# A change to a kernel

A Trainium2 kernel in Tile. Each change is traced through the code before it is run; then its result is given, and at the end why.

## The inputs

From the reference program:

~~~python
D_MODEL = 1024
BATCH = 1
SEQ = 1024
DEPTH = 2
GRID_W = 64
CTX_LEN = 256
N_MIXERS = 2
EXPAND = 2
D_INNER = EXPAND * D_MODEL
HG_HEAD_DIM = 128
HG_HEADS = D_INNER // HG_HEAD_DIM
HG_CHUNK = 32
N_HG_LAYERS = (DEPTH + 1) // 2
MLA_NOPE_DIM = 128
MLA_ROPE_DIM = 64
MLA_V_DIM = 128
MLA_HEADS = D_INNER // MLA_V_DIM
MLA_Q_RANK = D_MODEL // 4
MLA_KV_RANK = D_MODEL // 8
MLA_SCALE = (MLA_NOPE_DIM + MLA_ROPE_DIM) ** -0.5
N_MLA_LAYERS = DEPTH // 2
ROPE_THETA = 10000.0
ROPE_AXIS_DIM = MLA_ROPE_DIM // 2
Q_BLOCK = 128
NORM_EPS = 1e-6
kernel_name = "hybrid_hgrn2_mla_dit_trunk"
_drawn_inputs = setup_inputs
def setup_inputs(seed: int = 0) -> dict:
    key = jax.random.key(seed)
    ks = jax.random.split(key, 20)
    f32 = jnp.float32
    def w(k, shape, fan_in):
        return jax.random.normal(k, shape, f32) * fan_in ** -0.5
    def gain(k, shape):
        return 1.0 + 0.1 * jax.random.normal(k, shape, f32)
    mla_in = MLA_Q_RANK + MLA_KV_RANK + MLA_ROPE_DIM + D_INNER
    return {
        "x": jax.random.normal(ks[0], (BATCH, SEQ, D_MODEL), f32),
        "c": jax.random.normal(ks[1], (BATCH, D_MODEL), f32),
        "ctx": jax.random.normal(ks[2], (BATCH, CTX_LEN, D_MODEL), f32),
        "c_ctx": jax.random.normal(ks[3], (D_MODEL,), f32),
        "ada_w": w(ks[4], (DEPTH, D_MODEL, 3 * D_MODEL), D_MODEL),
        "ada_b": 0.02 * jax.random.normal(ks[5], (DEPTH, 3 * D_MODEL), f32),
        "norm_pre": gain(ks[6], (DEPTH, D_MODEL)),
        "norm_post": gain(ks[7], (DEPTH, D_MODEL)),
        "hg_w_in": w(ks[8], (N_HG_LAYERS, D_MODEL, 5 * D_INNER), D_MODEL),
        "hg_lb_logits": jax.random.normal(ks[9], (N_HG_LAYERS, 2, D_INNER), f32),
        "hg_o_norm": gain(ks[10], (N_HG_LAYERS, HG_HEAD_DIM)),
        "hg_w_out": w(ks[11], (N_HG_LAYERS, D_INNER, D_MODEL), D_INNER),
        "mla_w_in": w(ks[12], (N_MLA_LAYERS, D_MODEL, mla_in), D_MODEL),
        "mla_qa_norm": gain(ks[13], (N_MLA_LAYERS, MLA_Q_RANK)),
        "mla_w_qb": w(ks[14], (N_MLA_LAYERS, MLA_Q_RANK, MLA_HEADS * (MLA_NOPE_DIM + MLA_ROPE_DIM)), MLA_Q_RANK),
        "mla_kva_norm": gain(ks[15], (N_MLA_LAYERS, MLA_KV_RANK)),
        "mla_w_kvb": w(ks[16], (N_MLA_LAYERS, MLA_KV_RANK, MLA_HEADS * (MLA_NOPE_DIM + MLA_V_DIM)), MLA_KV_RANK),
        "mla_w_out": w(ks[17], (N_MLA_LAYERS, D_INNER, D_MODEL), D_INNER),
    }
def setup_inputs(seed=0):
    import zlib
    import numpy as np
    out = dict(_drawn_inputs(seed))
    spreads = {}
    factors = {'mla_qa_norm': 4.019}
    for name, (base, spread) in spreads.items():
        noise = np.random.default_rng([zlib.crc32(name.encode()), seed]).standard_normal(out[name].shape)
        drawn = base * np.exp(spread * noise) if base else spread * noise
        out[name] = __import__('jax').numpy.asarray(drawn.astype(out[name].dtype))
    for name, factor in factors.items():
        out[name] = (out[name] * factor).astype(out[name].dtype)
    return out
~~~

## The kernel

This version passes the check below. Parts that the changes do not touch are left out, as marked.

~~~python
from contextlib import ExitStack
from itertools import chain
import numpy as np
import concourse.bass as bass
import concourse.tile as tile
from concourse import mybir
F32 = mybir.dt.float32
F32R = mybir.dt.float32r
U8 = mybir.dt.uint8
AF = mybir.ActivationFunctionType
ALU = mybir.AluOpType
AX = mybir.AxisListType
PSUM = bass.MemoryType.PSUM
DRAM = bass.MemoryType.DRAM
P = 128
EPS = 1e-6
ROPE = 64
KVR = 128
QR = 256
def v32(ap):
    return ap.bitcast(F32)
def sub(base, off, dims):
    return bass.AP(
        tensor=base.tensor,
        offset=base.offset + off,
        ap=[list(base.ap[0])] + [list(d) for d in dims],
    )
class Net:
    def __init__(self, ctx, tc, a, dims):
        self.ctx, self.tc, self.nc, self.a = ctx, tc, tc.nc, a
        self.D, self.NH, self.NC, self.NL = dims
        self.KT = self.D // P
        self.NT = self.NC + self.NL
        self.DI = self.NH * P
        self.groups = [
            (g, min(4, self.NT - g)) for g in range(0, self.NT, 4)
        ]
        self.uid = 0
        self.qgs = [(b, min(4, self.NL - b)) for b in range(0, self.NL, 4)]
    def t(self, pool, shape, dt, tag, **kw):
        self.uid += 1
        return pool.tile(shape, dt, tag=tag, name=f"{tag}_{self.uid}", **kw)
# ... lines 43 to 56 left out
    def col(self, name):
        off, shape = VEC[name]
        n = int(np.prod(shape))
        v = self.vec[:, off : off + n]
        return v
    def rsq(self, pool, ss, n, width):
        nc = self.nc
        m = self.t(pool, [P, width], F32, "rsq_m")
        nc.gpsimd.tensor_scalar(m, ss, 1.0 / n, EPS, ALU.mult, ALU.add)
        nc.gpsimd.tensor_tensor(m, m, self.nhalf[:, :width], ALU.pow)
        return m
# ... lines 68 to 83 left out
    def silu_rows(self, pool, tmp):
        nc, t, D = self.nc, self.t, self.D
        rows = []
        for s, name in enumerate(("c_ctx", "c")):
            c = t(tmp, [P, D], F32, "ada")
            nc.sync.dma_start(c, self.a[name].unsqueeze(0).broadcast_to([P, D]))
            r = t(pool, [P, D], F32, f"silu{s}")
            nc.scalar.activation(r, c, AF.Sigmoid)
            nc.vector.tensor_tensor(r, r, c, ALU.mult)
            rows.append(r)
        return rows
    def load_mask(self):
        nc = self.nc
        for lev in range(7):
            raw = self.t(self.wpool, [P, P], F32, "raw")
            nc.sync.dma_start(raw, self.a["mask"][:, lev])
            nc.vector.tensor_copy(self.mask[:, lev], raw)
    def ada_tile(self, pool, wtag, rows, layer, n, streams):
        nc, t = self.nc, self.t
        w = t(pool, [P, self.D], F32, wtag)
        nc.sync.dma_start(w, self.a["ada_wT"][layer, n * P : (n + 1) * P, :])
        for i, s in enumerate(streams):
            dst = w if i == len(streams) - 1 else t(self.wpool, [P, self.D], F32, "raw")
            nc.vector.scalar_tensor_tensor(
                dst, w, 1.0, rows[s], ALU.mult, ALU.mult,
                accum_out=self.mod[:, layer, s, n : n + 1],
            )
    def ada_fix(self, layer, part, s):
        nc, KT = self.nc, self.KT
        v = lambda name: self.col(name).rearrange("p (l n) -> p l n", l=2)[:, layer]
        m = self.mod[:, layer, s, part * KT : (part + 1) * KT]
        nc.vector.tensor_add(m, m, v("ada_b")[:, part * KT : (part + 1) * KT])
        if part == 1:
            nc.vector.scalar_tensor_tensor(
                self.gain[:, layer, s], m, 1.0, v("norm_pre"), ALU.add, ALU.mult
            )
        if part == 2:
            nc.vector.tensor_mul(m, m, v("norm_post"))
    def ada_load(self, pool, k):
        for part in range(2):
            w = self.t(pool, [P, self.KT, P], F32, "adap" if (part, k) in ADA_PE else "ada")
            if (part, k) in ADA_PE:
                src = self.a["ada_nat"][part, k]
            else:
                n = part * self.KT + k
                src = self.a["ada_wT"][0, n * P : (n + 1) * P, :].rearrange("p (k c) -> p k c", c=P)
            self.nc.sync.dma_start(w, src)
            self.adas[part, k] = w
    def ada_first(self, pool, pp, ptag, rows, part, k):
# ... lines 133 to 141 left out
        else:
            src = self.mod[:, 0, :, n]
            w2 = w.rearrange("p k c -> p (k c)")
            for s in range(2):
                nc.vector.scalar_tensor_tensor(
                    w2 if s else t(pool, [P, D], F32, "adaj"), w2, 1.0, rows[s], ALU.mult, ALU.mult,
                    accum_out=self.mod[:, 0, s, n : n + 1],
                )
# ... lines 150 to 154 left out
    def silu_cols(self, pool):
        nc, t, KT = self.nc, self.t, self.KT
        cv = self.col("cvec").rearrange("p (s k) -> p k s", s=2)
        sg = t(pool, [P, KT, 2], F32, "csig")
        self.csil = t(pool, [P, KT, 2], F32, "csil")
        nc.scalar.activation(sg, cv, AF.Sigmoid)
        nc.vector.tensor_mul(self.csil, cv, sg)
        self.adas = {}
        self.bias1 = t(pool, [P, 2 * KT], F32, "bias1")
        nc.gpsimd.tensor_copy(self.bias1[:, :KT], self.col("ada_b")[:, :KT])
        nc.gpsimd.tensor_scalar(self.bias1[:, KT:], self.col("ada_b")[:, KT : 2 * KT], 1.0, None, ALU.add)
    def gate_row(self, pool, pp, ptag, out, layer, s, tag="dg", eng=None):
        nc, KT = self.nc, self.KT
        for h in range(0, KT, 4):
            n = min(4, KT - h)
            ps = self.t(pp, [P, 512], F32, ptag)
            for j in range(n):
                dg = self.t(pool, [P, P], F32, tag)
                c = 2 * KT + h + j
                (eng or nc.vector).tensor_scalar(
                    dg, self.ident, self.mod[:, layer, s, c : c + 1], None, ALU.mult
                )
                nc.tensor.matmul(ps[:, j * P : (j + 1) * P], self.ones, dg, start=True, stop=True)
            nc.scalar.copy(out[:, h * P : (h + n) * P], ps[:, : n * P])
            yield
    def stream(self, tok):
        return 0 if tok < self.NC else 1
    def split(self, hi, lo, src, scale=None, eng=None):
        nc = self.nc
        if scale is not None:
            nc.scalar.activation(hi, src, AF.Copy, scale=scale)
            nc.vector.scalar_tensor_tensor(lo, src, scale, v32(hi), ALU.mult, ALU.subtract)
            return
        nc.scalar.copy(hi, src)
        (eng or nc.vector).tensor_tensor(lo, src, v32(hi), ALU.subtract)
    def hidden_stats(self, pool, g, xs, jtag="sqj", act=False, jpool=None):
        nc, t = self.nc, self.t
        t0, n = g
        ss = t(pool, [P, n], F32, "ss")
        for j in range(n):
            junk = t(jpool or pool, [P, self.D], F32, jtag)
            nc.scalar.activation(junk, xs[j], AF.Square, accum_out=ss[:, j : j + 1])
        r = self.rsq(pool, ss, self.D, n)
        for j in range(n):
            if act:
                nc.scalar.activation(xs[j], xs[j], AF.Copy, scale=r[:, j : j + 1])
            else:
                nc.vector.tensor_scalar(xs[j], xs[j], r[:, j : j + 1], None, ALU.mult)
    def hidden_k(self, pool, pp, ptag, layer, g, xs, hh, hl, k, tag="h32", act=None):
        nc, t = self.nc, self.t
        t0, n = g
        ps = t(pp, [P, 512], F32, ptag)
        for j in range(n):
            nc.tensor.transpose(
                ps[:, j * P : (j + 1) * P], xs[j][:, k * P : (k + 1) * P], self.ident
            )
        h32 = t(pool, [P, 512], F32, tag)
        j = 0
        while j < n:
            s = self.stream(t0 + j)
            e = j
            while e < n and self.stream(t0 + e) == s:
                e += 1
            nc.scalar.activation(
                h32[:, j * P : e * P], ps[:, j * P : e * P], AF.Identity,
                bias=self.mod[:, layer, s, k : k + 1],
                scale=self.gain[:, layer, s, k : k + 1],
            )
            j = e
        sl = slice(t0 * P, (t0 + n) * P)
        (nc.scalar.copy if act else nc.vector.tensor_copy)(hh[:, k, sl], h32[:, : n * P])
        nc.vector.tensor_tensor(hl[:, k, sl], h32[:, : n * P], v32(hh[:, k, sl]), ALU.subtract)
    def hidden(self, pool, pp, ptag, layer, g, xs, hh, hl, tag="h32", jtag="sqj", act=False, jpool=None):
        self.hidden_stats(pool, g, xs, jtag, act, jpool)
        for k in range(self.KT):
            self.hidden_k(pool, pp, ptag, layer, g, xs, hh, hl, k, tag, act)
    def mm3(self, ps, lh, ll, rh, rl, first, last):
        mm = self.nc.tensor.matmul
        mm(ps, lh, rh, start=first, stop=False)
        mm(ps, ll, rh, start=False, stop=False)
        mm(ps, lh, rl, start=False, stop=last)
    def pair(self, pool, shape, tag):
        lo = self.t(pool, shape, F32R, tag + "l")
        hi = self.t(pool, shape, F32R, tag + "h")
        return hi, lo
    def split_part(self, hi, lo, src, k):
        n = min(self.KT - k, max(1, self.KT // 2))
        sl = slice(k, k + n)
        raw = self.t(self.wpool, [P, n, P], F32, "raw")
        self.nc.sync.dma_start(raw, src[:, sl])
        self.split(hi[:, sl], lo[:, sl], raw)
    def load_split(self, pool, src, shape, tag, raws=None, eng=None):
        nc = self.nc
        hi, lo = self.pair(pool, shape, tag)
        step = max(1, 1024 // int(np.prod(shape[2:])))
        for k in range(0, shape[1], step):
            sl = slice(k, min(k + step, shape[1]))
            raw = self.t(raws or self.wpool, [P, sl.stop - k] + shape[2:], F32, "raw")
            nc.sync.dma_start(raw, src[:, sl])
            self.split(hi[:, sl], lo[:, sl], raw, eng=eng)
        return hi, lo
    def gates(self, h, m, ps, G, st, pool):
        nc, t = self.nc, self.t
        lb, om = self.lbs[:, 0], self.lbs[:, 1]
        half = G // 2
        if m == 0:
            q = st["q"] = t(pool, [P, G], F32, "q")
            nc.scalar.activation(q, ps, AF.Sigmoid)
            nc.vector.tensor_tensor(q, q, ps, ALU.mult)
            st["T"] = t(pool, [P, 2, G], F32, "T0")
            st["K"] = t(pool, [P, 2, G], F32, "K")
            st["QX"] = t(pool, [P, G], F32, "QX")
            st["QY"] = t(pool, [P, G], F32, f"QY{G}")
        else:
            d = m - 1
            T, K = st["T"], st["K"]
            even, odd = ((st["QY"], st["QX"]), (st["QX"], st["QY"]))[d]
            nc.scalar.activation(T[:, d], ps, AF.Sigmoid)
            fo = (0, [[2, half], [G + 1, 2]])
            bo = (G, [[2, half], [1 - G, 2]])
            kk = sub(K[:], *(fo, bo)[d])
            nc.scalar.activation(kk, ps.rearrange("p (a b) -> p a b", b=2), AF.Sigmoid, scale=-1.0)
            nc.vector.tensor_scalar(
                T[:, d], T[:, d], om[:, d, h : h + 1], lb[:, d, h : h + 1], ALU.mult, ALU.add
            )
            two = lambda x: x.rearrange("p (a b) -> p a b", b=2)
            for par, dst in ((0, even), (1, odd)):
                pick = lambda x: two(x)[:, :, par]
                nc.vector.scalar_tensor_tensor(
                    pick(dst[:]), pick(T[:, d]), om[:, d, h : h + 1], pick(st["q"][:]), ALU.mult, ALU.mult
                )
            if d == 0:
                kd = st["kd"] = t(pool, [P, G], F32, "kd")
                nc.vector.tensor_scalar(two(kd[:]), kk, om[:, d, h : h + 1], None, ALU.mult)
            else:
                kd = st["kd"]
                nc.vector.scalar_tensor_tensor(
                    two(kd[:]), kk, om[:, d, h : h + 1], two(kd[:]), ALU.mult, ALU.add
                )
    def products(self, pp, st, G, lhs, rhs, lev):
        nc, t = self.nc, self.t
        n = G // P
        ps = t(pp, [P, 512], F32, "lv")
        for c in range(n):
            sl = slice(c * P, (c + 1) * P)
            nc.tensor.matmul(ps[:, sl], lhs[:, sl], rhs[:, sl], start=True, stop=True)
        A = st["A"]
        p3 = ps[:, :G].rearrange("p (c t) -> p c t", t=P)
        if lev < 0:
            nc.scalar.copy(A, p3)
        elif lev == 6:
            nc.scalar.copy(A[:64, :, 64:], p3[:64, :, 64:])
            nc.scalar.copy(A[64:, :, :64], p3[64:, :, :64])
        else:
            nc.vector.copy_predicated(
                A, self.mask[:, lev].unsqueeze(1).broadcast_to([P, n, P]), p3
            )
    def levels(self, pool, pp, st, G):
        nc, t = self.nc, self.t
        n = G // P
        st["A"] = t(pool, [P, n, P], F32, f"A{n}")
        self.products(pp, st, G, st["kd"], st["q"], -1)
        XK, YK = st["K"][:, 0], st["K"][:, 1]
        XQ, YQ = st["QX"][:], st["QY"][:]
        T = st["T"]
        for lev in range(7):
            B = 1 << lev
            L = G // B
            self.products(pp, st, G, XK, XQ, lev)
            NK = t(pool, [P, G], F32, "KX") if lev < 6 else st["K"][:, 0]
            NQ = t(pool, [P, G], F32, f"QF{G}" if lev == 6 else "QX")
# ... lines 326 to 353 left out
            T = T2
            XK, XQ = NK[:] if lev < 6 else NK, NQ[:]
        st["KF"], st["KB"], st["QF"], st["QB"], st["T7"] = XK, YK, XQ, YQ, T
    def states(self, pool, pp, st, g, V, US):
        nc, t = self.nc, self.t
        c0, n = g
        NC, NT = self.NC, self.NT
# ... lines 361 to 374 left out
    def recur(self, sts, US):
        nc = self.nc
        NC, NT = self.NC, self.NT
# ... lines 378 to 392 left out
    def readout(self, h, pool, pp, st, g, V, Z, US, prev, yT):
# ... lines 394 to 396 left out
        for j in range(n):
# ... lines 398 to 403 left out
            for i, (l, r) in enumerate(ops):
                nc.tensor.matmul(o[:, sl], l, r, start=i == 0, stop=i == len(ops) - 1)
        ss = t(pool, [P, 4], F32, "oss")
        for j in range(n):
            junk = t(pool, [P, P], F32, "ojunk")
            nc.scalar.activation(
                junk, o[:, j * P : (j + 1) * P], AF.Square, accum_out=ss[:, j : j + 1]
            )
        r = self.rsq(pool, ss[:, :n], P, n)
        for j in range(n):
            nc.vector.scalar_tensor_tensor(
# ... lines 415 to 422 left out
        nc.sync.dma_start(yT[h][:, c0 * P : (c0 + n) * P], y[:, : n * P])
    def load_qfb(self, wpool, h):
        return [
            self.load_split(wpool, self.a["w_qfb"][h, :, m], [P, self.KT, P], "w", eng=self.nc.gpsimd)
            for m in range(3)
        ]
    def feed(self, pss, wq, g, hh, hl, k):
        sl = slice(g[0] * P, (g[0] + g[1]) * P)
        for ps, (wh, wl) in zip(pss, wq):
            self.mm3(ps, wh[:, k], wl[:, k], hh[:, k, sl], hl[:, k, sl], k == 0, k == self.KT - 1)
    def hgrn(self, pool, wpool, pp, hh, hl, yT, wq0, ps0, side, late):
        nc, t, KT, a = self.nc, self.t, self.KT, self.a
        for h in range(self.NH):
            wq = wq0 if h == 0 else self.load_qfb(wpool, h)
            sts = []
            for c0, n in self.groups:
                G = n * P
# ... lines 440 to 456 left out
            wv = [
                self.load_split(wpool, a["w_vz"][h, :, k : k + kh], [P, kh, 2 * P], "w", eng=nc.gpsimd)
                for k in range(0, KT, kh)
            ]
            V = t(pool, [P, self.NT, P], F32, "V")
            Z = t(pool, [P, self.NT, P], F32, "Z")
# ... lines 463 to 472 left out
                nc.vector.tensor_tensor(Z[:, c : c + m], Z[:, c : c + m], ps[:, :m, P:], ALU.mult)
            US = t(pool, [P, 2, self.NT, P], F32, "US")
            for g, st in zip(self.groups, sts):
                self.states(pool, pp, st, g, V, US)
            prev = self.recur(sts, US)
            for g, st in zip(self.groups, sts):
                self.readout(h, pool, pp, st, g, V, Z, US, prev, yT)
            side(h)
    def op_load(self, ypool, w, yT, k, tiles, keep=None, raws=None):
        nc, t, D = self.nc, self.t, self.D
        if keep is None:
            W = self.load_split(self.wpool, w[k], [P, 2, D // 2], "w", raws)
        elif k in keep:
            W = keep[k]
        else:
            own = len(keep) > W_BUFS["wl"]
            W = keep[k] = self.load_split(
                keep["pool"] if own else self.wpool, w[k], [P, 2, D // 2], f"kw{k}" if own else "w", raws
            )
        o, m = tiles[0] * P, len(tiles)
        lo = t(ypool, [P, m * P], F32R, "pyl")
        hi = t(ypool, [P, m * P], F32R, "pyh")
        yr = t(ypool, [P, m * P], F32, "pyr")
        nc.sync.dma_start(yr, yT[k][:, o : o + m * P])
        self.split(hi, lo, yr)
        return [x.rearrange("p a b -> p (a b)") for x in W] + [hi, lo]
    def op_mm(self, acc, ld, j, k, first=None, last=None):
        wh, wl, hi, lo = ld
        N = min(self.D, 512)
        first, last = k == 0 if first is None else first, k == self.NH - 1 if last is None else last
        sl = slice(j * P, (j + 1) * P)
        for b, ps in enumerate(acc):
            bl = slice(b * N, (b + 1) * N)
            self.mm3(ps[:, :N], hi[:, sl], lo[:, sl], wh[:, bl], wl[:, bl], first, last)
    def op_run(self, groups, load, accs, done):
        NH = self.NH
        live = {}
        acc = {}
        last = NH * len(groups) + max(len(g) for g in groups)
        for s in range(last):
            q0 = s // NH
            if q0 < len(groups):
                live[s] = load(groups[q0], s % NH)
            for q in range(max(0, q0 - 1), min(len(groups), q0 + 1)):
                g = groups[q]
                for j in reversed(range(len(g))):
                    k = s - NH * q - j
                    if not 0 <= k < NH:
                        continue
                    if k == 0:
                        acc[q, j] = accs(q, j)
                    self.op_mm(acc[q, j], live[s - j], j, k)
                    if k == NH - 1:
                        done(g[j], acc[q, j], g, j == len(g) - 1)
            live.pop(s - 4, None)
    def post(self, pool, pss, x, gate, eng):
        nc, t = self.nc, self.t
        nb = len(pss)
        N = min(self.D, 512)
        ss = t(pool, [P, 4], F32, "pss")
        for b, ps in enumerate(pss):
            junk = t(pool, [P, 512], F32, "pjunk")
            nc.scalar.activation(junk[:, :N], ps[:, :N], AF.Square, accum_out=ss[:, b : b + 1])
        if nb == 2:
            nc.gpsimd.tensor_tensor(ss[:, 2:3], ss[:, 0:1], ss[:, 1:2], ALU.add)
            s = ss[:, 2:3]
        else:
            s = ss[:, 0:1]
        r = self.rsq(pool, s, self.D, 1)
        for b, ps in enumerate(pss):
            bl = slice(b * N, (b + 1) * N)
            y = t(pool, [P, 512], F32, "py")
            nc.vector.scalar_tensor_tensor(y[:, :N], ps[:, :N], r[:, 0:1], gate[:, bl], ALU.mult, ALU.mult)
            eng.tensor_tensor(x[:, bl], x[:, bl], y[:, :N], ALU.add)
    def mla_in(self, pool, pp, kp, a, hh, hl, st):
        nc, t, KT, NC, NT = self.nc, self.t, self.KT, self.NC, self.NT
        wa = [
            self.load_split(kp if k else self.wpool, a["w_a"][:, k : k + 2], [P, 2, 448], "wa" if k else "w")
            for k in range(0, KT, 2)
        ]
        kg, qg = self.col("kva_norm"), self.col("qa_norm")
        for c in range(NT):
            lat = c >= NC
            n = 448 if lat else 192
            sl = slice(c * P, (c + 1) * P)
            ps = t(pp, [P, 512], F32, ("g", "gr")[c % 2])
            for k in range(KT):
                wh, wl = (x[:, k % 2, :n] for x in wa[k // 2])
                self.mm3(ps[:, :n], hh[:, k, sl], hl[:, k, sl], wh, wl, k == 0, k == KT - 1)
            ss = t(pool, [P, 2], F32, "mss")
            junk = t(pool, [P, QR], F32, "t2")
            nc.scalar.activation(junk[:, :KVR], ps[:, :KVR], AF.Square, accum_out=ss[:, 0:1])
            r = self.rsq(pool, ss[:, 0:1], KVR, 1)
            kn = t(pool, [P, KVR + 2 * ROPE], F32, "kn")
            nc.vector.tensor_scalar(kn[:, :KVR], ps[:, :KVR], r, None, ALU.mult)
            nc.vector.tensor_copy(st["vh"][:, c], kn[:, :KVR])
            nc.vector.tensor_tensor(st["vl"][:, c], kn[:, :KVR], v32(st["vh"][:, c]), ALU.subtract)
            kp2 = kn[:, KVR:].rearrange("p (a b) -> p a b", a=2)
            if lat:
                tb = self.rope[:, c - NC]
                x = ps[:, KVR : KVR + ROPE]
                xs = sub(x, ROPE // 2, [[-(ROPE // 2), 2], [1, ROPE // 2]])
                u = t(pool, [P, ROPE], F32, "ku")
                w = t(pool, [P, ROPE], F32, "kw")
                hf = ROPE // 2
                two = lambda v: v.rearrange("p (a b) -> p a b", a=2)
                nc.vector.tensor_tensor(two(u), two(x), tb[:, :1].broadcast_to([P, 2, hf]), ALU.mult)
                nc.vector.tensor_tensor(two(w), xs, tb[:, 1:], ALU.mult)
                nc.vector.tensor_tensor(kp2[:, 0], u, w, ALU.add)
            else:
                nc.vector.tensor_copy(kp2[:, 0], ps[:, KVR : KVR + ROPE])
            nc.vector.tensor_copy(kp2[:, 1], kp2[:, 0])
            tp = t(pp, [P, 512], F32, "tp")
            nc.tensor.transpose(tp[:, :P], kn[:, :KVR], self.ident)
            nc.tensor.transpose(tp[:, P : 2 * P], kn[:, KVR:], self.ident)
            k32 = t(pool, [P, P], F32, "k32")
            nc.scalar.activation(k32, tp[:, :P], AF.Copy, scale=kg)
            self.split(st["kh"][:, sl], st["kl"][:, sl], k32)
            nc.scalar.copy(st["kr"][:, sl], tp[:, P : 2 * P])
            nc.vector.tensor_tensor(
                st["kr"][64:, sl], tp[64:, P : 2 * P], v32(st["kr"][64:, sl]), ALU.subtract
            )
            if lat:
                j = c - NC
                nc.scalar.activation(junk, ps[:, 192:448], AF.Square, accum_out=ss[:, 1:2])
                r = self.rsq(pool, ss[:, 1:2], QR, 1)
                qn = t(pool, [P, QR], F32, "qn")
                nc.vector.tensor_scalar(qn, ps[:, 192:448], r, None, ALU.mult)
                q32 = t(pool, [P, 2, P], F32, "q32")
                for k in range(2):
                    nc.tensor.transpose(tp[:, (2 + k) * P : (3 + k) * P], qn[:, k * P : (k + 1) * P], self.ident)
                    nc.scalar.activation(q32[:, k], tp[:, (2 + k) * P : (3 + k) * P], AF.Copy, scale=qg[:, k : k + 1])
                js = slice(j * P, (j + 1) * P)
                self.split(st["qh"][:, :, js], st["ql"][:, :, js], q32)
    def mla_rope(self, pool, zpool, pp, kp, a, st, qrD):
        nc, t, NL, NH = self.nc, self.t, self.NL, self.NH
        W = NH * ROPE
        N = min(512, W)
        nh = N // ROPE
        hf = ROPE // 2
        wr = {
            (k, b): self.load_split(kp, a["w_rope"][:, k : k + 1, b * N : (b + 1) * N], [P, 1, N], "wa")
            for b in range(W // N) for k in range(2)
        }
        for b in range(W // N):
            for j in range(NL):
                js = slice(j * P, (j + 1) * P)
                ps = t(pp, [P, 512], F32, ("g", "gr")[j % 2])
                for k in range(2):
                    wh, wl = wr[k, b]
                    self.mm3(ps[:, :N], st["qh"][:, k, js], st["ql"][:, k, js], wh[:, 0], wl[:, 0], k == 0, k == 1)
                u = t(zpool, [P, 512], F32, "zst")
                w = t(pool, [P, 512], F32, "t3")
                tb = self.rope[:, j]
                h4 = lambda x: x[:, :N].rearrange("p (h a r) -> p h a r", a=2, r=hf)
# ... lines 628 to 634 left out
                yield
    def mla_z(self, pool, wpool, pp, ptag, a, hh, hl, zT):
        nc, t, KT, NC, NL = self.nc, self.t, self.KT, self.NC, self.NL
        lead = min(3, self.NH)
# ... lines 639 to 642 left out
        for h, b in order:
            if h not in wz:
                wz[h] = self.load_split(wpool, a["w_z"][h], [P, KT, P], "w")
            wh, wl = wz[h]
            n = min(4, NL - b) * P
# ... lines 648 to 656 left out
    def attn_prep(self, pool, pp, a, st, qrD, zT, h, box):
        nc, t, NL = self.nc, self.t, self.NL
        LQ = NL * P
# ... lines 660 to 680 left out
        if h % 2 == 0:
# ... lines 682 to 685 left out
            for b, n in self.qgs:
# ... lines 687 to 698 left out
                yield
        qah = t(self.wpool, [P, LQ], F32R, "wl")
        qal = t(self.wpool, [P, LQ], F32R, "wh")
        for b, n in self.qgs:
            sl = slice(b * P, (b + n) * P)
# ... lines 704 to 709 left out
    def attn_scores(self, pool, pp, st, box, i, prs):
        nc, t, NT = self.nc, self.t, self.NT
        mm = nc.tensor.matmul
        LK = NT * P
# ... lines 714 to 754 left out
    def attn_values(self, pool, pp, st, box, u, prs, yT):
        nc, t, NT = self.nc, self.t, self.NT
        tiles = [i for i in (2 * u, 2 * u + 1) if i < self.NH * self.NL]
        h, b = divmod(tiles[0], self.NL)
        n = len(tiles)
        N = n * P
# ... lines 761 to 798 left out
    def attend(self, pool, pp, a, st, qrD, zT, yT, box, tail):
        NL, NH = self.NL, self.NH
        n = NH * NL
        self.pv = self.t(pp, [P, 2, 2 * P], F32, "pv")
        prs = {}
        steps = []
        for h in range(1, NH):
            t0 = NL * (h - 1) + 3 + AT_LAG
            g = self.attn_prep(pool, pp, a, st, qrD, zT, h, box)
            gap = min(0.9, (NL - 4 - AT_LAG) / 5)
            steps += [(t0 + (e + (PREP_LATE if e > 1 and h % 2 == 0 else 0)) * gap, g) for e in range(6)]
        nb = -(-self.NT * P // 512)
        for i in range(n):
            g = self.attn_scores(pool, pp, st, box, i, prs)
            steps += [(i + b / nb, g) for b in range(nb)]
            steps += [(i + (nb - 1) / nb + EXP_AT[min(b, 2)], g) for b in range(nb)]
            steps += [(i + NORM_AT, g)]
        np_ = -(-self.NT // 2)
        for u in range(-(-n // 2)):
            g = self.attn_values(pool, pp, st, box, u, prs, yT)
            steps += [(2 * u + 2 + AT_LAG + e * 2 / np_, g) for e in range(np_ + PV_LAG + 2)]
        steps += [(n + TAIL_AT + TAIL_GAP * k, tail) for k in range(NH)]
        steps = sorted(enumerate(steps), key=lambda x: (x[1][0], x[0]))
        for _, (_, g) in steps:
            next(g, None)
VEC = {}
def vec_layout(D, NH):
    KT = D // P
    off = 0
    VEC.clear()
    for name, shape in (
        ("ada_b", (2, 3 * KT)),
        ("norm_pre", (2, KT)),
        ("norm_post", (2, KT)),
        ("lb", (2, NH)),
        ("o_norm", (1,)),
        ("qa_norm", (QR // P,)),
        ("kva_norm", (1,)),
        ("cvec", (2, KT)),
    ):
        VEC[name] = (off, shape)
        off += int(np.prod(shape))
    return off
def body(tc, a, out, dims):
    D, NH, NC, NL = dims
    NT = NC + NL
    with ExitStack() as ctx:
        net = Net(ctx, tc, a, dims)
        nc, t = net.nc, net.t
        cpool = ctx.enter_context(tc.tile_pool(name="cpool", bufs=1, reuse_waits="tile"))
        dpool = ctx.enter_context(tc.tile_pool(name="dpool", bufs=1, space=DRAM))
        net.consts(cpool)
        yT0 = [t(dpool, [P, NT * P], F32, f"yT0_{h}") for h in range(NH)]
        x1 = t(dpool, [NL * P, D], F32, "x1")
        qrD = t(dpool, [NL, P, NH * ROPE], F32, "qrD")
        zT = [t(dpool, [P, NL * P], F32, f"zT_{h}") for h in range(NH)]
        yT1 = [t(dpool, [P, NL * P], F32, f"yT1_{h}") for h in range(NH)]
        def load_x(x, tk):
            src = a["ctx"][tk * P : (tk + 1) * P] if tk < NC else a["x"][(tk - NC) * P : (tk - NC + 1) * P]
            nc.sync.dma_start(x, src)
        TP = lambda st_, name, bufs, **kw: st_.enter_context(
            tc.tile_pool(name=name, bufs=bufs, reuse_waits="tile", **kw)
        )
        wpool = Bufs(TP(ctx, "wpool", 1), W_BUFS)
        net.wpool = wpool
        hctx = ExitStack()
        hpool = TP(hctx, "hpool", 1)
        hshape = [P, net.KT, NT * P]
        hh, hl = t(hpool, hshape, F32R, "hh"), t(hpool, hshape, F32R, "hl")
        rctx = ExitStack()
        rpool = TP(rctx, "rpool", 1, side="right")
        gctx, p2 = ExitStack(), ExitStack()
        ga = TP(gctx, "hga", 2, space=PSUM)
        pp = Split(ga, {"g", "lv"}, TP(p2, "hgb", 2, space=PSUM))
        with ExitStack() as c1:
            pool = Bufs(TP(c1, "start", 1), START_BUFS)
            net.silu_cols(pool)
            g0, g1, rest = net.groups[0], net.groups[1:2], net.groups[2:]
            AH = min(5, net.KT)
            net.ada_load(pool, 0)
            rows = net.silu_rows(rpool, pool)
            xs = [t(pool, [P, D], F32, "x") for _ in range(g0[1])]
            for j, x in enumerate(xs):
                load_x(x, j)
            net.ada_load(pool, 1)
            net.bounds(pool)
            net.hidden_stats(pool, g0, xs)
            wq0 = [net.pair(wpool, [P, net.KT, P], "w") for m in range(3)]
            def part(i):
                for m, (hi, lo) in enumerate(wq0):
                    net.split_part(hi, lo, a["w_qfb"][0, :, m], i)
            part(0)
            for k in range(2, AH):
                net.ada_load(pool, k)
            if net.KT > 1:
                part(net.KT // 2)
            ps0 = [[t(pp, [P, 512], F32, tag)[:, : g0[1] * P] for tag in ("g", "g", "o")]]
            xb = []
            for k in range(net.KT):
                if k + AH < net.KT:
                    net.ada_load(pool, k + AH)
                elif k + AH == net.KT:
                    for g in g1:
                        for j in range(g[1]):
                            xb.append(t(pool, [P, D], F32, ("ada", "adap")[j % 2]))
                            load_x(xb[-1], g[0] + j)
                for part in (1, 0):
                    net.ada_first(pool, pp, "lv", rows, part, k)
                net.hidden_k(pool, pp, "tp", 0, g0, xs, hh, hl, k, act=True)
                net.feed(ps0[0], wq0, g0, hh, hl, k)
                if k == max(0, net.KT - 3):
                    for g in g1:
                        net.hidden_stats(pool, g, xb, act=True)
            net.load_mask()
            for g in g1:
                ps0.append([t(pp, [P, 512], F32, "o")[:, : g[1] * P]])
                for k in range(net.KT):
                    net.hidden_k(pool, pp, "tp", 0, g, xb, hh, hl, k)
                    net.feed(ps0[1], wq0, g, hh, hl, k)
        todo = [(0, 2 * net.KT + k, (0, 1)) for k in range(net.KT)]
        todo += [(1, k, (0, 1)) for k in range(2 * net.KT)]
        todo += [(1, 2 * net.KT + k, (1,)) for k in range(net.KT)]
        yctx = ExitStack()
        with ExitStack() as c2:
            pool = Bufs(TP(c2, "hg", 1), HG_BUFS)
            share = -(-len(todo) // max(1, NH - 2))
            gates, rowgen = [], iter(())
            def side(h):
                nonlocal rowgen
                for layer, n, streams in todo[h * share : (h + 1) * share]:
                    net.ada_tile(wpool, "raw", rows, layer, n, streams)
                if gates:
                    next(rowgen, None)
                elif (h + 1) * share >= len(todo):
                    for layer, part, s in ((0, 2, 0), (0, 2, 1), (1, 0, 0), (1, 0, 1), (1, 1, 0), (1, 1, 1), (1, 2, 1)):
                        net.ada_fix(layer, part, s)
                    rctx.close()
                    gpool = TP(yctx, "gate", 1, side="right")
                    for s in range(2):
                        gates.append(t(gpool, [P, D], F32, f"gate{s}"))
                    rowgen = chain(*(net.gate_row(pool, pp, "tp", gates[s], 0, s, "ojunk", nc.gpsimd) for s in range(2)))
            def late():
                for g in rest:
                    x2 = t(pool, [P, g[1], D], F32, "US")
                    xs = [x2[:, j] for j in range(g[1])]
                    for j, x in enumerate(xs):
                        load_x(x, g[0] + j)
                    net.hidden(pool, pp, "tp", 0, g, xs, hh, hl, "ev", "raw", True, wpool)
            net.hgrn(pool, wpool, pp, hh, hl, yT0, wq0, ps0, side, late)
            for _ in rowgen:
                pass
            opg = [[0, 1]] + [list(range(i, min(i + 3, NT))) for i in range(2, NT, 3)]
            carve = Carve([t(hpool, hshape, F32R, tag) for tag in ("hh", "hl")])
            acc0 = [[t(ga, [P, 512], F32, tag) for _ in range(-(-D // 512))] for tag in ("g", "lv")]
            for k in range(NH):
# ... lines 954 to 959 left out
        with ExitStack() as c3:
# ... lines 961 to 965 left out
            def settle():
                for g, xs in hid:
                    net.hidden(pool, ga, "g", 1, (g[0], len(g)), xs, hh, hl, act=True)
                hid.clear()
            lead = min(PRE, NH - 3)
            def load(g, k):
                nonlocal hh, hl
                pre = g == opg[1] and k < lead
                if g == opg[1] and k == lead + 2:
                    hh, hl = t(hpool, hshape, F32R, "hh"), t(hpool, hshape, F32R, "hl")
                    settle()
                return net.op_load(carve if pre else pyp, a["w_o"], yT0, k, g, raws=None if pre else pyp)
            def done(tk, pss, g, end):
                x = t(pool, [P, D], F32, "x")
                load_x(x, tk)
                net.post(pool, pss, x, gates[net.stream(tk)], nc.gpsimd)
                if tk >= NC:
                    nc.sync.dma_start(x1[(tk - NC) * P : (tk - NC + 1) * P], x)
                xs.append(x)
                if end:
                    hid.append((g, list(xs)))
                    xs.clear()
                    if g != opg[0]:
                        settle()
            def accs(q, j):
                src, tag = ((ob, "ab"), (ob, "ac"), (ga, "lv"))[j]
                return [t(src, [P, 512], F32, tag) for _ in range(-(-D // 512))]
            for j in range(2):
                done(j, acc0[j], opg[0], j == 1)
            net.op_run(opg[1:], load, accs, done)
            zs = net.mla_z(zpool, wpool, ga, "lv", a, hh, hl, zT)
            for _ in range(Z_FIRST):
                next(zs, None)
# ... lines 999 to 1009 left out
            "qh": t(kpool, [P, 2, NL * P], F32R, "qh"),
            "ql": t(kpool, [P, 2, NL * P], F32R, "ql"),
        }
        with ExitStack() as c4:
            pool = wp = Bufs(TP(c4, "mi", 1), MI_BUFS)
            pp = Split(ga, {"g"}, TP(c4, "mip", 2, space=PSUM))
            net.rope = t(wp, [P, NL, 3, ROPE // 2], F32, "rope")
            nc.sync.dma_start(net.rope, a["rope"])
            net.mla_in(pool, pp, wp, a, hh, hl, st)
            for _ in range(Z_MID):
                next(zs, None)
            for _ in net.mla_rope(pool, zpool, pp, wp, a, st, qrD):
                next(zs, None)
        actx = ExitStack()
        early = Bufs(TP(actx, "ae", 1, side="right"), AT_BUFS)
        ep = Bufs(TP(actx, "aep", 1, space=PSUM, side="right"), AT_PSUM)
        box = {}
        units = NH * -(-NL // 4) - Z_MID - Z_FIRST - NL * max(1, NH * ROPE // 512)
        for _ in range(max(0, units - Z_LAST)):
            next(zs, None)
        for _ in net.attn_prep(early, ep, a, st, qrD, zT, 0, box):
            pass
        for _ in zs:
            pass
        gctx.close()
        zctx.close()
        hctx.close()
        sctx = ExitStack()
        sp = TP(sctx, "atp", 4, space=PSUM)
        nb = -(-D // 512)
        accs = lambda pool, tag, m: [[t(pool, [P, 512], F32, tag) for _ in range(nb)] for _ in range(m)]
        mg = [[0, 1], [2, 3], [4, 5]] + [[j] for j in range(6, NL)]
        head = []
        def lead():
            head.extend(accs(sp, "s", 2))
            for k in range(K_LEAD if NH > K_LEAD else NH // 2):
                ld = net.op_load(mo, a["w_mo"], yT1, k, mg[0])
                for j in range(2):
                    net.op_mm(head[j], ld, j, k, k == 0, False)
                yield
        with ExitStack() as c5:
            pool = Split(early, EARLY, Bufs(TP(c5, "at", 1), AT_BUFS))
            pp = Split(ep, EARLY, sp)
            with tc.manual_schedule(engines=AT_ORDER):
                net.attend(pool, pp, a, st, qrD, zT, yT1, box, lead())
        actx.close()
        kctx.close()
        with ExitStack() as c6:
            kw = TP(c6, "kw", 1)
            raws = TP(c6, "raws", RAW_MO)
            ys = Bufs(TP(c6, "ys", 1), YS_BUFS)
            pool = Bufs(TP(c6, "po2", 1), PO_BUFS)
            ob = TP(c6, "ob2", 4, space=PSUM)
            gate = t(pool, [P, D], F32, "gate")
            for _ in net.gate_row(pool, ob, "acc", gate, 1, 1):
                pass
            keep = {"pool": kw}
            def done(g, acc):
                for tk, pss in zip(g, acc):
                    x = t(raws, [P, D], F32, "raw")
                    nc.sync.dma_start(x, x1[tk * P : (tk + 1) * P])
                    net.post(pool, pss, x, gate, nc.vector)
                    nc.sync.dma_start(out[tk * P : (tk + 1) * P], x)
            k0 = K_LEAD if NH > K_LEAD else NH // 2
            ks = list(range(k0, NH)) + list(range(k0))
            for i, g in enumerate(mg):
                acc = accs(*((sp, "s") if i % 2 == 0 else (ob, "acc")), len(g)) if i else head
                run = ks if i else ks[: NH - k0]
                for k in run:
                    outer = len(keep) <= W_BUFS["wl"]
                    ld = net.op_load(ys if i else mo, a["w_mo"], yT1, k, g, keep, None if outer else raws)
                    for j in range(len(g)):
                        net.op_mm(acc[j], ld, j, k, i > 0 and k == run[0], k == run[-1])
                done(g, acc)
        octx.close()
        sctx.close()
ADA_PE = {(0, 0), (1, 0), (1, 1), (1, 2), (1, 4), (1, 5), (1, 7)}
START_BUFS = {"ada": 6, "adap": 4, "adaj": 1, "x": 4, "sqj": 1, "h32": 2, "rsq_m": 2, "ss": 2}
PY_BUFS = {"raw": 4, "pyl": 4, "pyh": 4, "pyr": 3}
PO_BUFS = {"x": 5, "h32": 2, "py": 2, "pjunk": 1, "sqj": 1, "dg": 2, "rsq_m": 2, "ss": 2, "pss": 2}
PRE = 3
K_LEAD = 8
PREP_LATE = 0.5
TWIN = lambda nc: nc.gpsimd.tensor_copy
RAW_MO = 4
YS_BUFS = {"pyr": 6, "pyl": 4, "pyh": 4}
TAIL_AT = 0.2
TAIL_GAP = 0.45
W_BUFS = {"wl": 4, "wh": 4, "raw": 2}
MI_BUFS = {"wal": 3, "wah": 3, "t2": 1, "t3": 1, "kn": 2, "rsq_m": 2, "mss": 2, "ku": 1, "kw": 1}
AT_BUFS = {
    "qr": 1, "wk": 2, "qrh0": 2, "qrl0": 2, "qrh1": 2, "qrl1": 2, "pr": 7, "ph": 4, "pl": 4,
    "mx": 4, "sm": 4, "nm": 4, "rs": 4, "wvh": 2, "wvl": 2, "ya": 2, "oh": 2, "ol": 2,
}
Z_FIRST = 3
Z_MID = 4
Z_LAST = 5
EARLY = {"wk", "qr", "za0", "wv32", "wvh", "wvl", "wqh", "wql", "qrh0", "qrl0", "pt", "pv"}
AT_PSUM = {"s": 4, "pt": 3, "pv": 1}
G_TAG = "pt"
EXP_AT = (0.1, 0.25, 0.4)
NORM_ACT = (0, 2)
AT_PRIO = 60
EXP_PRIO = 0
NORM_AT = 1.0
SCALE = -float((128 + ROPE) ** -0.5)
AT_ORDER = {mybir.EngineType.PE}
AT_LAG = 1.0
PV_LAG = 2
HG_BUFS = {
    "q": 2, "K": 2, "KX": 2, "QX": 3, "QF512": 2, "QY512": 2, "A4": 2, "ev": 2,
    "rsq_m": 2, "oss": 2, "T7": 6, "ss": 1,
}
class Split:
    def __init__(self, first, tags, second):
        self.first, self.tags, self.second = first, tags, second
    def tile(self, shape, dt, tag, name, **kw):
        return (self.first if tag in self.tags else self.second).tile(shape, dt, tag=tag, name=name, **kw)
class Carve:
    def __init__(self, tiles):
        self.free = [x.rearrange("p a b -> p (a b)") for x in tiles]
    def tile(self, shape, dt, tag, name, **kw):
        n = int(np.prod(shape[1:]))
        i = 0 if self.free[0].shape[1] >= n else 1
        x, self.free[i] = self.free[i][:, :n], self.free[i][:, n:]
        return v32(x) if dt == F32 else x
class Bufs:
    def __init__(self, pool, bufs):
        self.pool, self.bufs = pool, bufs
    def tile(self, shape, dt, tag, name, **kw):
        return self.pool.tile(shape, dt, tag=tag, name=name, bufs=self.bufs.get(tag, 1), **kw)
def layouts(x, c, ctx, c_ctx, ada_w, ada_b, norm_pre, norm_post, hg_w_in, hg_lb_logits,
            hg_o_norm, hg_w_out, mla_w_in, mla_qa_norm, mla_w_qb, mla_kva_norm, mla_w_kvb,
            mla_w_out, grid_w=64, theta=10000.0):
    D = x.shape[-1]
    NL, NC = x.shape[1] // P, ctx.shape[1] // P
    KT = D // P
    DI = hg_w_out.shape[1]
    NH = DI // P
    f = np.float32
    cc = np.ascontiguousarray
    vec_layout(D, NH)
    cols = lambda v: np.asarray(v).reshape(-1, P).T
    vec = np.concatenate(
        [cols(v) for v in (ada_b, norm_pre, norm_post, hg_lb_logits[0], hg_o_norm, mla_qa_norm, mla_kva_norm, c_ctx, c)],
        axis=1,
    )
    W5 = hg_w_in[0].reshape(KT, P, 5, NH, P)
    w_qfb = W5[:, :, [0, 2, 3]].transpose(3, 1, 2, 0, 4)
    w_vz = W5[:, :, [1, 4]].transpose(3, 1, 0, 2, 4).reshape(NH, P, KT, 2 * P)
    wi = mla_w_in[0].reshape(KT, P, -1)
    order = [slice(QR, QR + KVR), slice(QR + KVR, QR + KVR + ROPE), slice(0, QR)]
    w_a = np.concatenate([wi[:, :, o] for o in order], axis=-1).transpose(1, 0, 2)
    w_z = wi[:, :, QR + KVR + ROPE :].reshape(KT, P, NH, P).transpose(2, 1, 0, 3)
    qb = mla_w_qb[0].reshape(2, P, NH, P + ROPE)
    w_rope = qb[..., P:].transpose(1, 0, 2, 3).reshape(P, 2, NH * ROPE)
    w_qn = qb[..., :P].reshape(QR, NH, P).transpose(1, 2, 0)
    kvb = mla_w_kvb[0].reshape(KVR, NH, 2 * P)
    w_abs = np.concatenate(
        [w_qn, kvb[..., :P].transpose(1, 2, 0), kvb[..., P:].transpose(1, 0, 2)], axis=-1
    )
    s = np.arange(P)
    mask = np.zeros((P, 7, P), f)
    for l in range(7):
        B = 1 << l
        mask[:, l] = (s[:, None] // (2 * B) == s[None] // (2 * B)) & (s[:, None] // B != s[None] // B)
    n = np.arange(NL * P)
# ... lines 1177 to 1182 left out
    ins = dict(
        x=x[0], c=np.asarray(c).reshape(-1), ctx=ctx[0], c_ctx=c_ctx, ada_wT=ada_w.transpose(0, 2, 1),
        ada_nat=ada_w[0][:, : 2 * D].reshape(KT, P, 2, KT, P).transpose(2, 3, 1, 0, 4), vec=vec,
        ident=np.eye(P, dtype=f), mask=mask, rope=rope, w_qfb=w_qfb, w_vz=w_vz,
        w_o=hg_w_out[0].reshape(NH, P, 2, D // 2), w_a=w_a, w_z=w_z, w_rope=w_rope, w_abs=w_abs,
        w_mo=mla_w_out[0].reshape(NH, P, 2, D // 2),
    )
    return {k: cc(v) for k, v in ins.items()}, (D, NH, NC, NL)
def kernel(**inputs):
# ... lines 1192 to 1195 left out
    a = {
        k: nc.dram_tensor(f"in_{k}", v.shape, mybir.dt.from_np(v.dtype), kind="ExternalInput").ap()
        for k, v in ins.items()
    }
    D, NH, NC, NL = dims
    out = nc.dram_tensor("out", (NL * P, D), F32, kind="ExternalOutput").ap()
# ... lines 1202 to 1206 left out
~~~

## The check

Each version is built for the chip and then run in the instruction-level simulator with its race detector on. The run must end, and the outputs must be finite and agree with the reference within bounds. A version can fail by a data race, a semaphore race, a deadlock, NaN or inf, wrong values, a read of memory that it has not written, or a refusal by the build. The simulator fills memory that was never written with NaN and refuses most reads of bytes that still belong to an earlier tile. Tile gives a tile its slot at its first write; tiles of one tag take their slots in the order in which the code first writes them, while other ready work may be reordered; a deadlock over slots is found when the kernel is built.

## Change 1, to the kernel above

~~~diff
--- before.py
+++ after.py
@@ -547,7 +547,7 @@
     def mla_in(self, pool, pp, kp, a, hh, hl, st):
         nc, t, KT, NC, NT = self.nc, self.t, self.KT, self.NC, self.NT
         wa = [
-            self.load_split(kp if k else self.wpool, a["w_a"][:, k : k + 2], [P, 2, 448], "wa" if k else "w")
+            self.load_split(kp if k else self.wpool, a["w_a"][:, k : k + 2], [P, 2, 448], "wa" if k > 2 else "w")
             for k in range(0, KT, 2)
         ]
         kg, qg = self.col("kva_norm"), self.col("qa_norm")
@@ -1096,7 +1096,7 @@
 TAIL_AT = 0.2
 TAIL_GAP = 0.45
 W_BUFS = {"wl": 4, "wh": 4, "raw": 2}
-MI_BUFS = {"wal": 3, "wah": 3, "t2": 1, "t3": 1, "kn": 2, "rsq_m": 2, "mss": 2, "ku": 1, "kw": 1}
+MI_BUFS = {"wal": 2, "wah": 2, "t2": 1, "t3": 1, "kn": 2, "rsq_m": 2, "mss": 2, "ku": 1, "kw": 1}
 AT_BUFS = {
     "qr": 1, "wk": 2, "qrh0": 2, "qrl0": 2, "qrh1": 2, "qrl1": 2, "pr": 7, "ph": 4, "pl": 4,
     "mx": 4, "sm": 4, "nm": 4, "rs": 4, "wvh": 2, "wvl": 2, "ya": 2, "oh": 2, "ol": 2,
~~~

### Trace

1. Hunks, in order.
 - `mla_in`: for KT = 8 the loop gives k = 0, 2, 4, 6. The tag of k = 2 becomes "w" (tiles "wl", "wh") while its pool stays `kp`, the "mi" pool; k = 4 and 6 keep "wa", k = 0 keeps `wpool` "w". Shape [P, 2, 448].
 - `MI_BUFS`: "wal" and "wah" drop from 3 slots to 2. "wl" and "wh" are absent there, so `self.bufs.get(tag, 1)` gives one slot each.

2. Does the k = 2 pair collide with `wpool`'s "wl"/"wh"? The pool is chosen by `kp if k else self.wpool`, so it lives in "mi". Its one slot per tag is asked for once in `mla_in`. `mla_rope` asks `kp` only for "wa". No second claimant appears in the printed lines.

3. Space: three slots of 2·448·4 = 3584 bytes per half before; two plus one afterwards, for each of hi and lo. The wr tiles are [P, 1, 512], 2048 bytes, and fit under 3584. The sum is unchanged.

4. Values in `mla_in`: `wa[k // 2]` indexes a list by position. Each pair is still written by `split(hi[:, sl], lo[:, sl], raw)` before its matmuls. All four pairs live until c = NT-1 = 9, in 1 + 1 + 2 slots. `mla_in` itself can run.

5. Who else used the third "wa" slot? `mla_rope` builds `wr` by `for b in range(W // N) for k in range(2)`, with W = 16·64 = 1024 and N = 512: four pairs, in order (0,0), (1,0), (0,1), (1,1) as (k, b). All four loads precede the first matmul in the code.
 - Two slots: (0,0) and (1,0) take those of w_a k = 4 and 6 after `mla_in`'s last matmul.
 - (0,1) must wait until (0,0) is released, whose last reader is the b = 0, j = 7 matmul. (1,1) waits likewise for (1,0).
 - With three slots, (0,1) had a slot at once and only (1,1) waited.

6. Is that wait harmless, since b = 0 needs only the first two pairs? The matmuls `wr[k, b]` with b = 0 indeed do. But each load first fills a `raw`: step = 1024 // 512 = 2, so one raw tile per pair, in `self.wpool`, where `W_BUFS` gives "raw" 2 slots. Raw for (0,1) and (1,1) can be filled by DMA, but neither can be released until its split has written hi and lo. Both raw slots are therefore held until the end of b = 0. Before the change one raw slot was held and the other kept circulating.

7. Does anything within b = 0 need a raw tile? After each j comes `yield`, then `next(zs, None)`, one step of `mla_z`. A new head runs `wz[h] = self.load_split(wpool, a["w_z"][h], [P, KT, P], "w")`, which needs one raw ([P, 8, 128], step 8). `Z_FIRST` + `Z_MID` = 7 of 32 units run earlier, two units per head; eight units follow during b = 0. Fifteen units cover at least eight heads, and `wpool` has only four "wl" slots, so several heads must be loaded inside this stretch, by first-write order behind the two stuck raws. The exact `order` is in left-out lines.

8. Could b = 0 finish ahead of those z steps by reordering? Its PSUM tags "g" and "gr" have two slots each, so j = 7 needs j = 5's bank freed, hence j = 5's vector work. That work writes `u = t(zpool, [P, 512], F32, "zst")`. The tile comes from `zpool`, the pool handed over for the z work; if `mla_z` stages its result under the same tag, j = 5's u must be first written after the z stagings of the units before it. Lines 648 to 656 that would show this are left out; the pool and tag name support it without proving it.

9. The cycle, by that reading: z staging waits for the z matmul, that for wz's split, that for a raw slot, that for the split of (0,1), that for the release of wr (0,0), that for the j = 7 matmul, that for the bank of j = 5, that for u, that for the z staging. Reordering cannot break it, because each link is a data need, a wait for a slot whose holders are still in use, or a first-write order within one tag.

10. Other places: the rope result's `t3` tile has its own single slot and is read and released within its j. Operands keep dtype F32R and engine, and no new access reads unwritten bytes.

11. Weighing: values and space hold. The single fault found is the loss of the third "wa" slot, which locks both raw slots while z loads inside b = 0 need them. The forecast is a slot deadlock found at the build, with the doubt resting on the unseen z staging and head order.

Verdict before the run: it deadlocks (chance of passing: 27 in 100).

### Result

The version deadlocked.

~~~text
DeadlockException: Deadlock detected!
Tile raw_3835_21480 (needed by I-21481, InstDMACopy from kernel.py::253) is waiting for a slot of tag 'raw' of pool 'wpool' (bufs=2); all of that tag's slots are held by raw_3821_21413, raw_3824_21419.
Tile wah_3820_21412 (needed by I-21415, InstTensorCopy from kernel.py::188) is waiting for a slot of tag 'wah' of pool 'mi' (bufs=2); all of that tag's slots are held by wah_3814_21400, wah_3817_21406.
Tile g_3864_21693 (needed by I-21694, InstMatmult from kernel.py::233) is waiting for a slot of tag 'g' of pool 'hga' (bufs=2); all of that tag's slots are held by g_3838_21513, g_3851_21603.
Tile gr_3869_21735 (needed by I-21736, InstMatmult from kernel.py::233) is waiting for a slot of tag 'gr' of pool 'mip' (bufs=2); all of that tag's slots are held by gr_3843_21555, gr_3856_21645.
If the tiles on a line above must be live at the same time, raise bufs= for their tag or give some of them another tag.
  line 1202, in kernel: with tile.TileContext(nc, schedule_with_timeline_sim=True) as tc:
~~~

## Trying a fix

Steps 5 to 7 found it: wah_3820 is the (0,1) pair, shut out by (0,0) and (1,0) in wah_3814 and wah_3817; raw_3821 and raw_3824 are the stuck raws, and raw_3835 waits behind them. The idle "mi" "w" slot can supply the third place.

~~~diff
--- before.py
+++ after.py
@@ -612,5 +612,5 @@
         hf = ROPE // 2
         wr = {
-            (k, b): self.load_split(kp, a["w_rope"][:, k : k + 1, b * N : (b + 1) * N], [P, 1, N], "wa")
+            (k, b): self.load_split(kp, a["w_rope"][:, k : k + 1, b * N : (b + 1) * N], [P, 1, N], "w" if b > k else "wa")
             for b in range(W // N) for k in range(2)
         }
~~~

Only (0,1) has b > k, so it takes "wl" and "wh" of "mi", free after the last matmul of mla_in. Its raw then circulates while (1,1) waits for (0,0), the state of the passing kernel. The 2048-byte halves fit slots already sized at 3584, so the space total stays. The remaining risk is a user of those tags in left-out lines, or a shifted placement; both look small. Chance of passing: 93 in 100.

The patched version passed the check.

The pass confirms that a third place for (0,1) is enough; the patched version was not run on a chip. It does not show how z output and the rope's "zst" tile queue. The patch cures the fault for the check, keeps every line of the change and adds no space; (1,1) still waits, as before the change. `MI_BUFS` with three "wal" and "wah" slots is no other place: its 7168 bytes more per partition do not fit beside the other open pools.

## Why change 1 failed

The deciding rule, from the code's slot counts and the message, is that a split that waits for its target's slot keeps the slot of its raw. Before the change, a third "wa" slot left one such split waiting in `mla_rope`, one fewer than the raw slots of `wpool`. With two waiting, weight loads interleaved with b = 0 had none.

On a chip. The build stops while the instructions are being ordered, so no program exists and nothing reaches a chip.

The trace in hindsight. Steps 5 to 7 decided it, and the message and the patched version bear them out. Step 8's "j = 7 needs j = 5's bank freed" is false: "gr" serves j = 1, 3, 5 and 7 with two slots, so j = 7 needs j = 3's bank. Step 9 repeats it in "the bank of j = 5"; that link and the u after it belong to j = 3. The "zst" link in step 8 rests on left-out lines and stays likely, as the message does not name it. Step 10's claim that `t3` is released within its j rests on left-out lines too.

To carry over. When a tag's slots are cut or a tile is moved to another tag, check every later user of the old tag, and count the shared staging slots that its blocked loads will hold while interleaved work needs the same ones.
